# A change to a kernel

A Trainium2 kernel in Tile. Each change is traced through the code before it is run; then its result is given, and at the end why.

## The inputs

From the reference program:

~~~python
D_MODEL = 1024
BATCH = 1
SEQ = 512
DEPTH = 1
PLE_DIM = 256
D_FF = 4 * D_MODEL
EPS = 1e-6
RET_HEADS = 4
RET_DK = 128
RET_DV = 256
RET_CHUNK = 128
RET_QK = RET_HEADS * RET_DK
RET_V = RET_HEADS * RET_DV
ATT_PATTERNS = ((128, 1), (512, 4), (2048, 16))
N_GROUPS = len(ATT_PATTERNS)
ATT_HEADS = 4
ATT_HD = 128
ATT_W = ATT_HEADS * ATT_HD
ROPE_THETA = 10000.0
N_BRANCH = 2
IN_SIZES = (RET_QK, RET_QK, RET_V, RET_V,
            N_GROUPS * ATT_W, N_GROUPS * ATT_W, N_GROUPS * ATT_W,
            N_BRANCH * D_MODEL)
D_IN = int(sum(IN_SIZES))
IN_OFFSETS = tuple(int(o) for o in np.cumsum(IN_SIZES)[:-1])
kernel_name = "hybrid_gated_retention_dilated_attn_block"
_drawn_inputs = setup_inputs
def setup_inputs(seed: int = 0) -> dict:
    key = jax.random.key(seed)
    ks = jax.random.split(key, 20)
    f32 = jnp.float32
    def nrm(k, shape, scale):
        return jax.random.normal(k, shape, f32) * scale
    def gain(k, shape):
        return 1.0 + 0.02 * jax.random.normal(k, shape, f32)
    return {
        "x": nrm(ks[0], (BATCH, SEQ, D_MODEL), 1.0),
        "p": nrm(ks[1], (DEPTH, BATCH, SEQ, PLE_DIM), 1.0),
        "w_in": nrm(ks[2], (DEPTH, D_MODEL, D_IN), D_MODEL ** -0.5),
        "b_gate": nrm(ks[3], (DEPTH, N_BRANCH * D_MODEL), 0.01),
        "g_mix": gain(ks[4], (DEPTH, D_MODEL)),
        "q_gain": gain(ks[5], (DEPTH, N_GROUPS, ATT_HD)),
        "k_gain": gain(ks[6], (DEPTH, N_GROUPS, ATT_HD)),
        "ret_gn": gain(ks[7], (DEPTH, RET_V)),
        "w_ret_out": nrm(ks[8], (DEPTH, RET_V, D_MODEL), RET_V ** -0.5),
        "w_att_out": nrm(ks[9], (DEPTH, ATT_W, D_MODEL), ATT_W ** -0.5),
        "w_o": nrm(ks[10], (DEPTH, D_MODEL, D_MODEL), D_MODEL ** -0.5),
        "g_mlp": gain(ks[11], (DEPTH, D_MODEL)),
        "w_up": nrm(ks[12], (DEPTH, D_MODEL, D_FF), D_MODEL ** -0.5),
        "w_down": nrm(ks[13], (DEPTH, D_FF, D_MODEL), D_FF ** -0.5),
        "g_ple": gain(ks[14], (DEPTH, D_MODEL)),
        "w_ple_proj": nrm(ks[15], (DEPTH, PLE_DIM, D_MODEL), PLE_DIM ** -0.5),
        "w_ple_gate": nrm(ks[16], (DEPTH, D_MODEL, D_MODEL), D_MODEL ** -0.5),
    }
def setup_inputs(seed=0):
    import zlib
    import numpy as np
    out = dict(_drawn_inputs(seed))
    spreads = {}
    factors = {'b_gate': 28.29,
     'g_mix': 4.202,
     'q_gain': 39.781,
     'k_gain': 39.525,
     'ret_gn': 21.755,
     'g_mlp': 12.223,
     'g_ple': 200.0,
     'p': 8.0,
     'w_ple_proj': 8.0,
     'w_ple_gate': 8.0}
    for name, (base, spread) in spreads.items():
        noise = np.random.default_rng([zlib.crc32(name.encode()), seed]).standard_normal(out[name].shape)
        drawn = base * np.exp(spread * noise) if base else spread * noise
        out[name] = __import__('jax').numpy.asarray(drawn.astype(out[name].dtype))
    for name, factor in factors.items():
        out[name] = (out[name] * factor).astype(out[name].dtype)
    return out
~~~

## The kernel

This version passes the check below. Parts that the changes do not touch are left out, as marked.

~~~python
from contextlib import ExitStack
import numpy as np
import concourse.bacc as bacc
import concourse.bass as bass
import concourse.tile as tile
from concourse import mybir
from concourse.bass_utils import run_bass_kernel_spmd
from concourse.masks import make_identity
F32 = mybir.dt.float32
F32R = mybir.dt.float32r
AF = mybir.ActivationFunctionType
ALU = mybir.AluOpType
AX = mybir.AxisListType
P = 128
S = 512
D = 1024
NT = S // P
KD = D // P
DFF = 4 * D
NF = DFF // 512
H = 4
HD = 128
NG = 3
DIL = 4
EPS = 1e-6
SCALE = HD ** -0.5
NEG = -3.0e38
WARM = 7
GG = (2, 4)
RQ, RK, RV, RG = 0, 512, 1024, 2048
AQ, AK, AV = 3072, 4608, 6144
GR, GA = 7680, 8704
def shape_constants():
    f = np.float32
    pos = np.arange(S, dtype=f)
    lin = np.arange(64, dtype=f) * f(1 / 63)
    ret = (1 / (10000.0 ** lin.astype(np.float64)).astype(f)).astype(f)
    rope = np.power(10000.0, (-np.arange(0, HD, 2, dtype=f) / f(HD)).astype(np.float64)).astype(f)
    cst = np.zeros((2, S, 2, HD), f)
    for n, fr in enumerate((rope, ret)):
        ang = (pos[:, None] * fr[None]).astype(np.float64)
        c, s = np.cos(ang).astype(f), np.sin(ang).astype(f)
        cst[n, :, 0] = np.concatenate([c, c], 1)
        cst[n, :, 1] = np.concatenate([-s, s], 1)
    i, j = np.arange(P)[:, None], np.arange(P)[None]
    mask = np.full((P, 4 * P), NEG, f)
    mask[:, 0:P][j >= i] = 0.0
    mask[:, P : 2 * P][j <= i] = 0.0
    mask[:, 2 * P : 3 * P][j <= i] = 0.0
    mask[:, 3 * P :][(j <= i) & ((i - j) % 4 == 0)] = 0.0
    log_g = np.log1p(-np.exp2(-5.0 - np.arange(H, dtype=np.float64)))
    dec = np.zeros((P, 2 * H + 1, P), f)
    for h in range(H):
        dec[:, h] = np.where(i <= j, np.exp(log_g[h] * np.maximum(j - i, 0)) * HD ** -0.5, 0.0)
        dec[:, H + h] = np.exp(log_g[h] * (j + 1))
        dec[:, 2 * H, h] = np.exp(log_g[h] * (P - 1 - i[:, 0])) * HD ** -0.5
    return {"c_rot": cst.reshape(2 * S, 2 * HD), "c_mask": mask, "c_dec": dec.reshape(P, -1)}
CHUNK_DECAY = [float(np.exp(P * np.log1p(-np.exp2(-5.0 - h)))) for h in range(H)]
def R(ap):
    return ap.bitcast(F32R)
class Block:
    def __init__(self, ctx, tc, a):
        self.tc, self.nc, self.a = tc, tc.nc, a
        pool = lambda n, b, **k: ctx.enter_context(tc.tile_pool(name=n, bufs=b, **k))
        self.const = pool("const", 1)
        self.wraw = pool("wraw", 6)
        self.wsp = pool("wsp", 4)
        self.bigp = pool("bigp", 16)
        self.tmpp = pool("tmpp", 12)
        self.tabp = pool("tabp", 4)
        self.sm = pool("sm", 8)
        self.psg = pool("psg", 4, space=bass.MemoryType.PSUM)
        self.psa = pool("psa", 4, space=bass.MemoryType.PSUM)
        self.dram = pool("dram", 1, space=bass.MemoryType.DRAM)
        self.n = 0
        self.ev = 0
        self.clock = 0
        self.queue = []
        self.done = set()
        self.pinned = False
        self.hook = None
        self.differences = {}
        self.plan, self.raws, self.loaded, self.used = [], [], [], 0
    def later(self, lag, fn, key=None):
        self.queue.append((self.clock + lag, fn, key))
    def pop(self, i):
        _, fn, key = self.queue.pop(i)
        fn()
        if key is not None:
            self.done.add(key)
    def tick(self):
        self.clock += 1
        for i, (ready, _, _) in enumerate(self.queue):
            if ready <= self.clock:
                self.pop(i)
                return
    def force(self, key):
        while key not in self.done:
            self.pop(0)
    def nm(self, s):
        self.n += 1
        return f"{s}{self.n}"
    def big(self, s="b"):
        return self.bigp.tile([P, 4, 512], F32, tag="big", name=self.nm(s))
    def tmp(self, s="t"):
        return self.tmpp.tile([P, 512], F32, tag="tmp", name=self.nm(s))
    def small(self, w, s="s"):
        return self.sm.tile([P, w], F32, tag=f"sm{w}", name=self.nm(s))
    def bank(self, s="pa"):
        return self.psa.tile([P, 512], F32, tag="psa", name=self.nm(s))
    def gbank(self, s="pg"):
        return self.psg.tile([P, 512], F32, tag="psg", name=self.nm(s))
    def evac(self, out, in_, scale=None):
        self.ev ^= 1
        if self.ev:
            self.nc.scalar.activation(out, in_, AF.Copy, **({} if scale is None else {"scale": scale}))
        elif scale is not None:
            self.nc.vector.tensor_scalar(out, in_, scale, None, op0=ALU.mult)
        else:
            self.nc.vector.tensor_copy(out, in_)
    AHEAD = 2
    def plan_rows(self, w, c0, nk, r0=0, g0=None):
        for u in range(nk // 2):
            self.plan.append((w[r0 + 256 * u : r0 + 256 * (u + 1), c0 : c0 + 512], None if g0 is None else g0 + 2 * u))
    def plan_seven(self, w, r0):
        q = lambda i, j, u: w[r0 + 512 * i + 256 * u : r0 + 512 * i + 256 * (u + 1), 512 * j : 512 * (j + 1)]
        n = len(self.plan)
        for u in range(2):
            self.plan.append(((q(1, 0, u), q(0, 0, u)), None))
            self.plan.append(((q(0, 1, u), q(1, 1, u)), None))
            self.plan.append((q(1, 1, u), None))
        for u in range(2):
            self.plan.append((q(0, 0, u), None))
        self.differences[n + 7] = [(n + 6 + u, n + 2 + 3 * u) for u in range(2)]
        for u in range(2):
            self.plan.append(((None, n + 6 + u, n + 2 + 3 * u), None))
        for u in range(2):
            self.plan.append(((q(1, 0, u), q(1, 1, u)), None))
        for u in range(2):
            self.plan.append(((q(0, 0, u), q(0, 1, u)), None))
    def plan_cols(self, w, c0, nk):
        for u in range(nk // 4):
            self.plan.append((w[512 * u : 512 * (u + 1), c0 : c0 + 256], None))
    def fetch(self, n):
        while len(self.raws) < min(len(self.plan), n):
            src, g0 = self.plan[len(self.raws)]
            add = None
            if isinstance(src, tuple):
                src, add = src[0], src[1:]
            if src is None:
                self.raws.append((self.raws[add[0]][0], add[1]))
                continue
            raw = self.wraw.tile([P, 1024], F32, tag="raw", name=self.nm("raw"))
            k = src.shape[0] // P
            raw = raw.rearrange("p (k n) -> p k n", k=k)
            rows = lambda v: v.rearrange("(k p) n -> p k n", p=P)
            self.nc.sync.dma_start(raw, rows(src))
            if add is not None:
                self.nc.gpsimd.dma_start(raw, rows(add[0]), accum_op=ALU.add)
            self.raws.append((raw, g0))
    def ahead(self, n):
        while len(self.loaded) < min(len(self.plan), self.used + n):
            i = len(self.loaded)
            self.fetch(i + 1)
            raw, g0 = self.raws[i]
            src = self.plan[i][0]
            if isinstance(src, tuple) and src[0] is None:
                g0 = None
            self.loaded.append(self.split_unit(raw, g0))
            for v, w in self.differences.get(i, ()):
                self.nc.vector.tensor_tensor(self.raws[v][0], self.raws[v][0], self.raws[w][0], op=ALU.subtract)
    def units(self, n):
        self.ahead(n + (0 if self.pinned else self.AHEAD))
        out = self.loaded[self.used : self.used + n]
        self.used += n
        return out
    def split_unit(self, raw, g0):
        nc = self.nc
        k = raw.shape[1]
        hi = self.wsp.tile([P, 1024], F32, tag="whi", name=self.nm("whi")).rearrange("p (k n) -> p k n", k=k)
        lo = self.wsp.tile([P, 1024], F32, tag="wlo", name=self.nm("wlo")).rearrange("p (k n) -> p k n", k=k)
# ... lines 182 to 191 left out
        else:
            for i in range(k):
                g = self.gcol[:, g0 + i : g0 + i + 1]
                self.pin(nc.scalar.activation(R(hi[:, i]), raw[:, i], AF.Copy, scale=g))
                nc.vector.scalar_tensor_tensor(R(lo[:, i]), raw[:, i], g, hi[:, i], op0=ALU.mult, op1=ALU.subtract)
        return R(hi), R(lo)
    def mm3(self, ps, sh, sl, mh, ml, first, last, more=False):
        t = self.nc.tensor
        t.matmul(ps, sh, mh, start=first, stop=False, skip_group_check=more)
        t.matmul(ps, sh, ml, start=False, stop=False, skip_group_check=more)
        t.matmul(ps, sl, mh, start=False, stop=last, skip_group_check=more)
    def rows_gemm(self, act, nk, consume, perm=False, group=2, need=None, halves=False, bank=None):
        banks = [None] * NT
        nu = nk // 2
        for u0 in range(0, nu, group):
            us = self.units(min(group, nu - u0))
            for t in range(NT):
                if need is not None:
                    need(t, u0)
                if u0 == 0:
                    banks[t] = (bank or self.gbank)()
                cols = [slice(0, 512)] if not (halves and t == NT - 1) else [slice(0, 256), slice(256, 512)]
                for c in cols:
                    if c.start:
                        banks[t] = self.gbank()
                    for u, (wh, wl) in enumerate(us):
                        for k in range(2):
                            kk = 2 * (u0 + u) + k
                            sh, sl = self.stat(act, kk, t, perm)
                            self.mm3(banks[t][:, c], sh, sl, wh[:, k, c], wl[:, k, c], kk == 0, kk == nk - 1)
                        if u0 + u < nu - 1:
                            self.tick()
                    if u0 + len(us) == nu:
                        if len(cols) > 1:
                            consume(t, banks[t], c)
                        else:
                            consume(t, banks[t])
                        self.tick()
    def stat(self, act, k, t, perm):
        out = []
        for part in act:
            c = part[k // 4][:, k % 4]
            out.append(R(c.rearrange("p (l r) -> p r l", r=DIL)[:, t] if perm else c[:, t * P : (t + 1) * P]))
        return out
    def cols_gemm(self, act, nk, consume):
        banks = [self.gbank(), self.gbank()]
        nu = nk // 4
        us = self.units(nu)
        for n in range(2):
            for u, (wh, wl) in enumerate(us):
                for k in range(4):
                    kk = 4 * u + k
                    c = slice(n * P, (n + 1) * P)
                    self.mm3(banks[n], wh[:, k, c], wl[:, k, c],
                             R(act[0][kk // 4][:, kk % 4]), R(act[1][kk // 4][:, kk % 4]),
                             kk == 0, kk == nk - 1)
                    if kk == nk - 1:
                        consume(n, banks[n])
                    if k % 2:
                        self.tick()
    def pin(self, ins):
        if self.pinned:
            self.tc.keep_in_program_order(ins)
    def rstd(self, ss, w, count):
        v, r = self.small(w, "v"), self.small(w, "r")
        self.nc.vector.tensor_scalar(v, ss, 1.0 / count, EPS, op0=ALU.mult, op1=ALU.add)
        self.nc.gpsimd.tensor_tensor(r, v, self.mhalf[:, :w], op=ALU.pow)
        return r
    def split_T(self, src, t, gcol, c, dst, bank=None):
        nc = self.nc
        for part in src:
# ... lines 263 to 266 left out
            for k in range(n):
# ... lines 268 to 273 left out
                nc.scalar.activation(R(hi), i, AF.Copy, scale=g)
                nc.vector.scalar_tensor_tensor(R(lo), i, g, hi, op0=ALU.mult, op1=ALU.subtract)
            if gcol is None:
                pv = ps.rearrange("p (k t) -> p k t", k=4)
# ... lines 278 to 281 left out
    def norm_T(self, x, t, goff, dst, key, lag):
        nc = self.nc
        ss = self.small(2, "ss")
        for h in range(2):
            j = self.tmp("j")
            self.pin(nc.scalar.activation(j, x[:, h * 512 : (h + 1) * 512], AF.Square, accum_out=ss[:, h : h + 1]))
        s1 = self.small(1, "s1")
        nc.vector.tensor_tensor(s1, ss[:, 0:1], ss[:, 1:2], op=ALU.add)
        r = self.rstd(s1, 1, D)
        for h in range(2):
            y = self.tmp("y")
            nc.vector.tensor_scalar(y, x[:, h * 512 : (h + 1) * 512], r, None, op0=ALU.mult)
            gain = None if goff is None else lambda k: self.gcol[:, goff + k : goff + k + 1]
            self.later(lag, lambda y=y, h=h: self.split_T([y], t, gain, 4 * h, dst), (key, t, h))
    def gain_row(self, name):
        out = []
        for h in range(2):
            g = self.a[name][0]
            t = self.tabp.tile([P, 512], F32, tag="tab", name=self.nm("gr"))
            self.nc.sync.dma_start(t, bass.AP(tensor=g.tensor, offset=g.offset + 512 * h, ap=[[0, P], [1, 512]]))
            out.append(t)
        return out
    def gain_T(self, x, t, h, gain, dst, key, lag, bank=None):
        y = x[:, h * 512 : (h + 1) * 512]
        if gain is not None:
            y = self.tmp("y")
            self.nc.vector.tensor_tensor(y, x[:, h * 512 : (h + 1) * 512], gain[h], op=ALU.mult)
        self.later(lag, lambda: self.split_T([y], t, None, 4 * h, dst, bank), (key, t, h))
    def mean_squares(self, x, v):
        nc = self.nc
        ss = self.small(2, "ss")
        for h in range(2):
            j = self.tmp("j")
            nc.scalar.activation(j, x[:, h * 512 : (h + 1) * 512], AF.Square, accum_out=ss[:, h : h + 1])
        s1 = self.small(1, "s1")
        nc.vector.tensor_tensor(s1, ss[:, 0:1], ss[:, 1:2], op=ALU.add)
        nc.vector.tensor_scalar(v, s1, 1.0 / D, EPS, op0=ALU.mult, op1=ALU.add)
    def new_act(self, nbig, s):
        return ([self.big(s + "h") for _ in range(nbig)], [self.big(s + "l") for _ in range(nbig)])
    def setup(self):
        nc, a = self.nc, self.a
        self.gcol = self.const.tile([P, 40], F32, name="gcol")
        xr = [self.big("xr") for _ in range(2)]
        self.x_cols = [xr[k // 4][:, k % 4] for k in range(KD)]
        for u in range(KD // 2):
            src, _ = self.plan[u]
            raw = self.wraw.tile([P, 1024], F32, tag="raw", name=self.nm("raw")).rearrange("p (k n) -> p k n", k=2)
# ... lines 329 to 344 left out
        self.ident = self.const.tile([P, P], F32, name="ident")
# ... lines 346 to 352 left out
        self.mhalf = self.const.tile([P, H], F32, name="mhalf")
        nc.gpsimd.memset(self.mhalf, -0.5)
    def load_tables(self):
        nc, a = self.nc, self.a
        self.rot_c = self.big("rotc")
        rc = self.rot_c.rearrange("p (s u) (v e) -> p s (u v) e", s=2, v=2)
        self.rc = rc
        self.mg = self.big("mg")
        self.mask = self.mg[:, 0]
        self.gains = self.mg.rearrange("p a b -> p (a b)")[:, 512:].rearrange("p (g n e) -> p g n e", g=NG, n=4)
        self.rot_rows(0)
        self.gain_rows(0, 1)
    def rot_rows(self, s):
        self.nc.sync.dma_start(self.rc[:, s], self.a["c_rot"][s * S : (s + 1) * S].rearrange("(t p) e -> p t e", p=P))
    def gain_rows(self, g0, g1):
        g, w = self.a["rot_gains"], 4 * HD
        self.nc.sync.dma_start(self.gains[:, g0:g1].rearrange("p g n e -> p (g n e)"),
                               bass.AP(tensor=g.tensor, offset=g.offset + w * g0, ap=[[0, P], [1, w * (g1 - g0)]]))
    def load_rest(self):
        self.nc.sync.dma_start(self.mask, self.a["c_mask"])
        self.gain_rows(1, NG)
        self.rot_rows(1)
    def first_panel(self, consume, tables):
        nc = self.nc
        self.hT = self.new_act(2, "h")
        us = []
        def split_x(k):
            g = self.gcol[:, k : k + 1]
            h, l = (part[k // 4][:, k % 4] for part in self.hT)
            self.pin(nc.scalar.activation(R(h), self.x_cols[k], AF.Copy, scale=g))
            nc.vector.scalar_tensor_tensor(R(l), self.x_cols[k], g, h, op0=ALU.mult, op1=ALU.subtract)
# ... lines 384 to 390 left out
        def part(t, k):
            wh, wl = us[k // 2]
            sh, sl = self.stat(self.hT, k, t, False)
            self.mm3(banks[t], sh, sl, wh[:, k % 2], wl[:, k % 2], k == 0, k == KD - 1)
# ... lines 395 to 416 left out
    def embed_load(self):
        self.pT = self.big("pT")
        self.p_raw = self.big("praw")[:, 0:2]
        self.nc.sync.dma_start(self.p_raw, self.a["p_cols"].rearrange("(k p) t -> p k t", p=P))
    def embed_split(self):
        nc, pT, raw = self.nc, self.pT, self.p_raw
        hi, lo = pT[:, 0:2], pT[:, 2:4]
        nc.scalar.activation(R(hi), raw, AF.Copy)
        nc.vector.tensor_tensor(R(lo), raw, hi, op=ALU.subtract)
    def embed(self):
        nc = self.nc
        hi, lo = self.pT[:, 0:2], self.pT[:, 2:4]
        self.pp_dram = self.dram.tile([S, D], F32, name="pp_dram", tag="pp_dram")
        for half in range(2):
            def store(t, ps):
                o = self.tmp("pp")
                self.evac(o, ps)
                nc.sync.dma_start(self.pp_dram[t * P : (t + 1) * P, 512 * half : 512 * (half + 1)], o)
            self.rows_gemm(([hi], [lo]), 2, store, bank=self.bank)
    def token_squares(self):
        nc = self.nc
        ss = self.ss_x = self.small(NT, "ss")
        for t in range(NT):
            j = self.big("j").rearrange("p a b -> p (a b)")[:, :D] if t == 0 else j
            self.tc.keep_in_program_order(
                nc.scalar.activation(j, self.x_tiles[t], AF.Square, accum_out=ss[:, t : t + 1]))
    def token_factors(self):
        nc, ss = self.nc, self.ss_x
        v = self.small(NT, "v")
        self.r = self.const.tile([P, NT], F32, name="r")
        nc.vector.tensor_scalar(v, ss, 1.0 / D, EPS, op0=ALU.mult, op1=ALU.add)
        self.floor = self.const.tile([P, NT], F32, name="floor")
        nc.vector.tensor_scalar(self.floor, v, EPS, None, op0=ALU.mult)
        nc.gpsimd.tensor_tensor(self.r, v, self.mhalf[:, :NT], op=ALU.pow)
        d = self.r_dram = self.dram.tile([S, 1], F32, name="r_dram", tag="r_dram")
        nc.sync.dma_start(d.rearrange("(t p) c -> p (t c)", p=P), self.r)
        self.r_perm = self.const.tile([P, NT], F32, name="r_perm")
        nc.sync.dma_start(self.r_perm, d.rearrange("(l r) c -> l (r c)", r=DIL))
    def spread_factors(self):
        self.r_free = self.tabp.tile([P, S], F32, tag="tab", name="r_free")
        self.nc.sync.dma_start(self.r_free, self.r_dram.rearrange("t c -> c t").to_broadcast([P, S]))
    def rotate(self, zn, C, Sn):
        nc = self.nc
        t1, t2, o = self.tmp("ro"), self.tmp("ro"), self.tmp("ro")
        v4 = lambda ap: ap.rearrange("p (h e) -> p h e", h=H)
        bc = lambda ap, w: ap.unsqueeze(1).to_broadcast([P, H, w])
        nc.vector.tensor_tensor(v4(t1), v4(zn), bc(C, HD), op=ALU.mult)
        for half in range(2):
            o0, i0 = half * 64, 64 - half * 64
            nc.vector.tensor_tensor(v4(t2)[:, :, o0 : o0 + 64], v4(zn)[:, :, i0 : i0 + 64],
                                    bc(Sn[:, o0 : o0 + 64], 64), op=ALU.mult)
        nc.vector.tensor_tensor(o, t1, t2, op=ALU.add)
        return o
    def heads_T(self, rots, perm, lag):
        out = self.big("hT")
        def head(h):
            ps = self.bank("ph")
            for t in range(NT):
                self.nc.tensor.transpose(ps[:, t * P : (t + 1) * P], rots[t][:, h * HD : (h + 1) * HD], self.ident)
            if perm:
                self.evac(out[:, h].rearrange("p (r l) -> p r l", r=DIL), ps.rearrange("p (l r) -> p r l", r=DIL))
            else:
                self.evac(out[:, h], ps)
        for h in range(H):
            self.later(lag, lambda h=h: head(h))
        return out
    def tables(self, g, n):
        C = self.tabp.tile([P, NT, HD], F32, tag="tab", name=self.nm("C"))
        Sn = self.tabp.tile([P, NT, HD], F32, tag="tab", name=self.nm("S"))
        for o, part, gi in ((C, 0, 2 * n), (Sn, 1, 2 * n + 1)):
            ins = self.nc.vector.tensor_tensor(
                o, self.rc[:, 0, :, part * HD : (part + 1) * HD],
                self.gains[:, g, gi].unsqueeze(1).to_broadcast([P, NT, HD]), op=ALU.mult)
            if g == 0:
                self.tc.keep_in_program_order(ins)
        return C, Sn
    def att_proj(self, g, n):
        nc = self.nc
        lazy = g == 0 and n == 0
        tabs = [] if lazy else [self.tables(g, n)]
        rots, factors = [], []
        def consume(t, ps):
            ss, v, r = self.small(H, "ss"), self.small(H, "v"), self.small(H, "r")
            j = self.tmp("j")
            for h in range(H):
                c = slice(h * HD, (h + 1) * HD)
                nc.scalar.activation(j[:, c], ps[:, c], AF.Square, accum_out=ss[:, h : h + 1])
            C, Sn = tabs[0]
            rots.append(self.rotate(ps, C[:, t], Sn[:, t]))
            if lazy and t == 0:
                self.token_factors()
            nc.vector.tensor_scalar(v, ss, 1.0 / HD, self.floor[:, t : t + 1], op0=ALU.mult, op1=ALU.add)
            nc.gpsimd.tensor_tensor(r, v, self.mhalf[:, :H], op=ALU.pow)
            if t:
                scale(t - 1)
            factors.append(r)
            if t == NT - 1:
                scale(t)
        def scale(t):
            o = rots[t].rearrange("p (h e) -> p h e", h=H)
            nc.vector.tensor_tensor(o, o, factors[t].unsqueeze(2).to_broadcast([P, H, HD]), op=ALU.mult)
        if lazy:
            self.first_panel(consume, lambda: tabs.append(self.tables(g, n)))
        else:
            self.rows_gemm(self.hT, KD, consume)
        return self.heads_T(rots, g > 0, 16 if lazy else 12)
    def v_proj(self, perm):
        v = self.big("v")
        r = self.r_perm if perm else self.r
        self.rows_gemm(self.hT, KD, lambda t, ps: self.evac(v[:, t], ps, r[:, t : t + 1]), perm=perm)
        return v
    def softmax(self, sc, w, nh, mask, m, l):
        nc = self.nc
        s, e = self.tmp("sm"), self.tmp("se")
        sv = s[:, : nh * w].rearrange("p (h e) -> p h e", h=nh)
        nc.vector.tensor_tensor(sv, sc[:, : nh * w].rearrange("p (h e) -> p h e", h=nh),
                                mask.unsqueeze(1).to_broadcast([P, nh, w]), op=ALU.add)
        nc.vector.tensor_reduce(m, sv, axis=AX.X, op=ALU.max)
        nb = self.small(nh, "nb")
        nc.vector.tensor_scalar(nb, m, -SCALE, None, op0=ALU.mult)
        for h in range(nh):
            c = slice(h * w, (h + 1) * w)
            nc.scalar.activation(e[:, c], s[:, c], AF.Exp, bias=nb[:, h : h + 1], scale=SCALE,
                                 accum_out=l[:, h : h + 1])
        return e
    def transpose4(self, e):
        ps = self.bank("pe")
        for k in range(4):
            self.nc.tensor.transpose(ps[:, k * P : (k + 1) * P], e[:, k * P : (k + 1) * P], self.ident)
        pT = self.tmp("pT")
        self.evac(pT, ps)
        return pT
    def attention(self, g):
        nc = self.nc
        if g == 0:
            with self.tc.manual_schedule(engines={nc.scalar.engine, nc.vector.engine}):
                qT = self.att_proj(g, 0)
                self.load_rest()
                kT = self.att_proj(g, 1)
        else:
            qT, kT = self.att_proj(g, 0), self.att_proj(g, 1)
        v = self.v_proj(g > 0)
        oT = self.big("oT")
        st = self.const.tile([P, NT, 2, H], F32, name=f"st{g}")
        def scores(r):
# ... lines 562 to 565 left out
            if not wide:
                sc = self.bank("sc")
                for h in range(H):
                    nc.tensor.matmul(sc[:, h * P : (h + 1) * P], qT[:, h, rs], kT[:, h, rs], start=True, stop=True)
                es.append(self.softmax(sc, P, H, self.mask[:, 128 * (g + 1) : 128 * (g + 2)], m, l))
            else:
                for hp in range(2):
                    sc = self.bank("sc")
                    for h in range(2):
                        nc.tensor.matmul(sc[:, h * 256 : (h + 1) * 256], qT[:, 2 * hp + h, rs],
                                         kT[:, 2 * hp + h, (r - 1) * P : (r + 1) * P], start=True, stop=True)
                    hs = slice(2 * hp, 2 * hp + 2)
                    es.append(self.softmax(sc, 256, 2, self.mask[:, 0:256], m[:, hs], l[:, hs]))
            for e in es:
                self.later(8, lambda e=e: pTs.append(self.transpose4(e)))
            self.later(15, lambda: values(r, wide, pTs), ("att", g, r))
        def values(r, wide, pTs):
            po = self.bank("po")
            for h in range(H):
# ... lines 585 to 589 left out
                for b, (vt, pt) in enumerate(blocks):
                    nc.tensor.matmul(po[:, h * P : (h + 1) * P], v[:, vt, h * HD : (h + 1) * HD], pt,
                                     start=b == 0, stop=b == len(blocks) - 1)
            pv = po.rearrange("p (h i) -> p h i", h=H)
# ... lines 594 to 598 left out
        for r in range(NT):
            self.later(2, lambda r=r: scores(r))
        return oT, st
    def to_strided(self, st):
        nc = self.nc
        d = self.dram.tile([S, 2 * H], F32, name="st_dram", tag="st_dram")
        nc.sync.dma_start(d.rearrange("(a u) c -> u a c", u=P), st.rearrange("p a k h -> p a (k h)"))
        out = self.const.tile([P, NT, 2, H], F32, name="st0p")
        nc.sync.dma_start(out.rearrange("p r k h -> p (r k h)"), d.rearrange("(l r) c -> l (r c)", r=DIL))
        return out
    def merge(self, groups, oh, ol):
        nc = self.nc
        groups[0] = (groups[0][0], self.to_strided(groups[0][1]))
        t3 = lambda s: self.sm.tile([P, NT, H], F32, tag="sm16", name=self.nm(s))
# ... lines 613 to 619 left out
        for g in range(NG):
            d, e, w = t3("d"), t3("e"), t3("w")
            nc.vector.tensor_tensor(d, ms[g], M2, op=ALU.subtract)
            nc.scalar.activation(e, d, AF.Exp, scale=SCALE)
            nc.vector.tensor_tensor(w, e, ls[g], op=ALU.mult)
            es.append(e)
            if den is None:
                den = w
            else:
                n = t3("n")
                nc.vector.tensor_tensor(n, den, w, op=ALU.add)
                den = n
        inv = t3("inv")
        nc.vector.reciprocal(inv, den)
        cs = []
        for g in range(NG):
            c = t3("c")
            nc.vector.tensor_tensor(c, es[g], inv, op=ALU.mult)
            cs.append(c)
        wide = self.tmp("cw")[:, : NG * H * NT]
        for g in range(NG):
            nc.vector.tensor_copy(wide[:, g * H * NT : (g + 1) * H * NT].rearrange("p (h r) -> p r h", h=H), cs[g])
        ps = self.bank("pc")
        nc.tensor.transpose(ps[: NG * H * NT, :P], wide, self.ident)
        turned = self.tmp("ct")[: NG * H * NT, :P]
        nc.scalar.activation(turned, ps[: NG * H * NT, :P], AF.Copy)
        cd = self.dram.tile([NG * H, S], F32, name="c_dram", tag="c_dram")
        nc.sync.dma_start(cd.rearrange("a (r l) -> (a r) l", r=DIL), turned)
        accs, spread = [None] * H, {}
        nat = lambda ap: ap.rearrange("p (l r) -> p r l", r=DIL)
        def load(h, g):
            c = spread[h, g] = self.tmp("cb")
            nc.sync.dma_start(c, cd[g * H + h : g * H + h + 1].to_broadcast([P, S]))
        def weigh(h, g):
            self.force(("att", g, NT - 1))
            t = self.tmp("mt")
            nc.vector.tensor_tensor(t, groups[g][0][:, h], spread.pop((h, g)), op=ALU.mult)
            if g == 0:
                accs[h] = t
                return
            n = self.tmp("mt")
            nc.vector.tensor_tensor(n, accs[h], t, op=ALU.add)
            accs[h] = n
            if g == NG - 1:
                av = n.rearrange("p (r l) -> p r l", r=DIL)
                nc.scalar.activation(R(nat(oh[:, h])), av, AF.Copy)
                nc.vector.tensor_tensor(R(nat(ol[:, h])), av, nat(oh[:, h]), op=ALU.subtract)
        items = [(h, g) for h in range(H) for g in range(NG)]
        for i, (h, g) in enumerate(items):
            if i == 0:
                for p in items[:3]:
                    self.later(4, lambda p=p: load(*p))
            def step(i=i, h=h, g=g):
                weigh(h, g)
                if i + 3 < len(items):
                    load(*items[i + 3])
            self.later(8, step, ("O", h, g))
    def ret_proj(self, extra=None):
        rots = []
        def consume(t, ps):
            z = self.tmp("rz")
            self.nc.scalar.activation(z, ps, AF.Copy, scale=self.r[:, t : t + 1])
            rots.append(self.rotate(z, self.rc[:, 1, t, :HD], self.rc[:, 1, t, HD:]))
            if extra is not None:
                extra(t, rots[t])
        self.rows_gemm(self.hT, KD, consume)
        return self.heads_T(rots, False, 9)
    def retention(self):
        nc = self.nc
        v4 = lambda ap: ap.rearrange("p (h e) -> p h e", h=H)
        inner = self.tabp.tile([P, H, P], F32, tag="tab", name="inner")
        qdec = self.tabp.tile([P, H, P], F32, tag="tab", name="qdec")
        kdec = self.const.tile([P, H], F32, name="kdec")
        for t, o in ((inner, 0), (qdec, H * P)):
            nc.sync.dma_start(t.rearrange("p h e -> p (h e)"), self.a["c_dec"][:, o : o + H * P])
        nc.sync.dma_start(kdec, self.a["c_dec"][:, 2 * H * P : 2 * H * P + H])
        kd, qd = self.big("kd"), self.big("qd")
        def decayed(t, k):
            if t < NT - 1:
                nc.vector.tensor_tensor(v4(kd[:, t]), v4(k), kdec.unsqueeze(2).to_broadcast([P, H, HD]), op=ALU.mult)
        qT = self.ret_proj()
        for h in range(H):
            def cross(h=h):
                v = lambda t: t[:, h, P:].rearrange("p (n i) -> p n i", i=P)
                nc.vector.tensor_tensor(v(qd), v(qT), qdec[:, h].unsqueeze(1).to_broadcast([P, NT - 1, P]), op=ALU.mult)
            self.later(8, cross)
        kT = self.ret_proj(decayed)
        A = ([], [])
        for pr in range(2):
            v = self.v_proj(False)
            G = self.big("G")
            def consume(t, ps):
                s = self.tmp("sg")
                r = self.r[:, t : t + 1]
                nc.scalar.activation(s, ps, AF.Sigmoid, scale=r)
                nc.vector.scalar_tensor_tensor(G[:, t], ps, r, s, op0=ALU.mult, op1=ALU.mult)
            self.rows_gemm(self.hT, KD, consume)
            for part in A:
                part.append(self.big("A"))
            for hh in range(2):
                self.ret_head(2 * pr + hh, (qT, kT, qd, kd), v, G, inner, A)
        return A
    def ret_head(self, h, qk, v, G, inner, A):
        nc = self.nc
        qT, kT, qd, kd = qk
        c = slice((h % 2) * 256, (h % 2) * 256 + 256)
        hs = slice(h * HD, (h + 1) * HD)
        sT, st = [], []
        def scores():
            sc = self.bank("rs")
            for n in range(NT):
                i = slice(n * P, (n + 1) * P)
                nc.tensor.matmul(sc[:, i], kT[:, h, i], qT[:, h, i], start=True, stop=True)
            t = self.tmp("rsT")
            v4 = lambda ap: ap.rearrange("p (n i) -> p n i", n=NT)
            nc.vector.tensor_tensor(v4(t), v4(sc), inner[:, h].unsqueeze(1).to_broadcast([P, NT, P]), op=ALU.mult)
            sT.append(t)
        def state(n):
            ps = self.bank("kv")[:, :256]
            nc.tensor.matmul(ps, kd[:, n, hs], v[:, n, c], start=True, stop=True)
            s = self.tmp("st")[:, :256]
            if n == 0:
                nc.scalar.activation(s, ps, AF.Copy)
            else:
                nc.vector.scalar_tensor_tensor(s, st[-1], CHUNK_DECAY[h], ps, op0=ALU.mult, op1=ALU.add)
            st.append(s)
        def values(i):
            y = self.bank("ry")[:, :256]
            ss = self.small(1, "ss")
            r = slice(i * P, (i + 1) * P)
            nc.tensor.matmul(y, sT[0][:, r], v[:, i, c], start=True, stop=i == 0)
            if i:
                nc.tensor.matmul(y, qd[:, h, r], st[i - 1], start=False, stop=True)
            At = self.tmp("At")
            nc.scalar.activation(At[:, 256:], y, AF.Square, accum_out=ss)
            r = self.rstd(ss, 1, 256)
            nc.vector.scalar_tensor_tensor(At[:, :256], y, r, G[:, i, c], op0=ALU.mult, op1=ALU.mult)
            self.later(3, lambda: self.split_T([At[:, :256]], i, lambda k: self.gcol[:, 8 + k : 9 + k], 2 * h, A),
                       ("A", h, i))
        self.later(0, scores)
        for n in range(NT - 1):
            self.later(0, lambda n=n: state(n))
        for i in range(NT):
            self.later(2, lambda i=i: values(i))
    def load_x(self):
        xb = [self.big("x1") for _ in range(2)]
        self.xs = [xb[t // 2].rearrange("p (t c) n -> p t (c n)", t=2)[:, t % 2] for t in range(NT)]
        for t in range(NT):
            self.nc.sync.dma_start(self.xs[t], self.a["x"][0, t * P : (t + 1) * P])
    def mix(self, A, O):
        nc = self.nc
        U, Z = [[None] * 4, [None] * 4], {}
        self.spread_factors()
        for pair in ((0, 2), (1, 3)):
            parts = {}
            for br, act, nk, bo in (("a", O, H, 24), ("r", A, KD, 16)):
                if pair[0] and br == "r":
                    self.load_x()
                for cc in pair:
                    sg = []
                    def gate(n, ps):
                        s = self.tmp("gs")
                        b = bo + 2 * cc + n
                        nc.vector.tensor_tensor(s, ps, self.r_free, op=ALU.mult)
                        nc.scalar.activation(s, s, AF.Sigmoid, bias=self.gcol[:, b : b + 1])
                        sg.append(s)
                    def branch(n, ps):
                        t = self.tmp("gt")
                        nc.vector.tensor_tensor(t, sg[n], ps, op=ALU.mult)
                        kk = 2 * cc + n
                        if br == "a":
                            parts[kk] = t
                            return
                        j = kk % 4
                        if kk < 4:
                            m = self.tmp("gm")
                            nc.gpsimd.tensor_tensor(m, t, parts[kk], op=ALU.add)
                            z = self.big("z").rearrange("p a (b t) -> p (a b) t", b=2)
                            nc.scalar.activation(z[:, 1], m[:, :256], AF.Copy)
                            Z[j] = z, m[:, 256:]
                        else:
                            z, a21 = Z.pop(j)
                            v = lambda ap: ap.rearrange("p (h t) -> p h t", h=2)
                            nc.vector.tensor_tensor(z[:, 0:8:7], v(t), v(parts[kk]), op=ALU.add)
                            for part, n in zip(U, ("uh", "ul")):
                                part[j] = self.big(n)
                            self.seven_left(z, a21, U, j)
                    self.cols_gemm(self.hT, KD, gate)
                    for h in range(H):
                        if br == "a":
                            self.force(("O", h, NG - 1))
                        else:
                            for i in range(NT):
                                self.force(("A", h, i))
                    self.cols_gemm(act, nk, branch)
        return U
    def plan_mix(self):
        for pair in ((0, 2), (1, 3)):
            for gate, w, nk in ((GA, self.a["w_att_out"][0], H), (GR, self.a["w_ret_out"][0], KD)):
                for cc in pair:
                    self.plan_cols(self.w_in, gate + 256 * cc, KD)
                    self.plan_cols(w, 256 * cc, nk)
    def seven_left(self, z, a21, U, j):
        nc = self.nc
        sub = lambda o, x, y: nc.vector.tensor_tensor(o, x, y, op=ALU.subtract)
        sub(z[:, 2], z[:, 1], z[:, 0])
        sub(z[:, 3:5], z[:, 0:2], z[:, 7:8].to_broadcast([P, 2, 256]))
        sub(z[:, 5], a21, z[:, 7])
        sub(z[:, 6], a21, z[:, 1])
        w = lambda t: t.rearrange("p a b -> p (a b)")[:, : 7 * 256]
        hi, lo, src = w(U[0][j]), w(U[1][j]), z[:, 1:8].rearrange("p a b -> p (a b)")
        nc.scalar.activation(R(hi), src, AF.Copy)
        nc.vector.tensor_tensor(R(lo), src, hi, op=ALU.subtract)
    def seven_gemm(self, U, xs, f, ready):
        nc = self.nc
        LEFT = {1: 3, 2: 4, 3: 0, 4: 6, 5: 1, 6: 5, 7: 2}
        banks = {}
        def product(m, bank, u, first, last):
            (wh, wl), = self.units(1)
            for p in range(2):
                if first and m != 1:
                    banks[bank, p] = self.gbank() if m in (3, 4) else self.bank("pb")
                ps = banks[bank, p]
                for k in range(2):
                    kk = 2 * u + k
                    c = slice(LEFT[m] * 256 + p * P, LEFT[m] * 256 + (p + 1) * P)
                    sh, sl = (R(U[i][kk].rearrange("p a b -> p (a b)")[:, c]) for i in range(2))
                    self.mm3(ps, sh, sl, wh[:, k], wl[:, k], first and k == 0, last and k == 1, m != bank)
                self.tick()
        X = lambda i, j, p: xs[2 * i + p][:, 512 * j : 512 * (j + 1)]
        def acc(i, j, p, v, sign=0):
            t, x = 2 * i + p, X(i, j, p)
            c = sign * NT + t
            nc.vector.scalar_tensor_tensor(x, v, f[:, c : c + 1], x, op0=ALU.mult, op1=ALU.add)
        def done(i, j, p):
            if ready is not None:
                ready(2 * i + p, j, banks.get((1, p)))
# ... lines 857 to 862 left out
        for p in range(2):
            t = self.tmp("m4")
            nc.scalar.activation(t, banks[4, p], AF.Copy)
            m4.append(t)
# ... lines 867 to 877 left out
        for p in range(2):
            nc.vector.tensor_tensor(m4[p], m4[p], banks[1, p], op=ALU.add)
            acc(0, 0, p, m4[p])
            acc(1, 1, p, m4[p])
# ... lines 882 to 892 left out
    def tail(self, mx):
# ... lines 894 to 898 left out
        v2 = self.const.tile([P, NT], F32, name="v2")
        f2 = self.const.tile([P, 2 * NT], F32, name="f2")
        r3 = self.const.tile([P, NT], F32, name="r3")
        one = self.const.tile([P, 2 * NT], F32, name="one")
# ... lines 903 to 905 left out
        def ready(t, j, free):
            late = (t < 2) == (j == 0)
            if not h2:
                h2.extend(self.new_act(2, "h2"))
            self.gain_T(xs[t], t, j, g2, h2, "h2", 2 * j if late else 1 + t // 2,
                        None if late else (lambda s: free) if t < 2 else self.gbank)
            left[t] -= 1
            if not left[t]:
                self.later(9, lambda: self.mean_squares(xs[t], v2[:, t : t + 1]), ("v2", t))
            if (t, j) == (3, 0):
                self.embed_split()
        with self.tc.manual_schedule(engines={nc.scalar.engine, nc.vector.engine}):
# ... lines 918 to 922 left out
            nc.vector.reciprocal(f2[:, :NT], v2)
            nc.vector.tensor_scalar(f2[:, NT:], f2[:, :NT], -1.0, None, op0=ALU.mult)
        h3 = None
        for f in range(NF // 2):
            U = [[self.big("uh") for _ in range(4)], [self.big("ul") for _ in range(4)]]
            Z = {}
            def act(b, j, ps):
                r = self.tmp("ur")
                nc.scalar.activation(r, ps, AF.Relu)
                if b == 0:
                    z = self.big("z").rearrange("p a (b t) -> p (a b) t", b=2)
                    a21 = self.tmp("a21")[:, :256]
                    Z[j] = z, a21
                    nc.scalar.activation(z[:, 1], r[:, :256], AF.Square)
# ... lines 937 to 941 left out
            for jj in range(2):
                for b in range(2):
                    self.cols_gemm(h2, KD, lambda n, ps: act(b, 2 * jj + n, ps))
            ready = None
            if f == NF // 2 - 1:
                h3 = self.new_act(2, "h3")
                halves = [0] * NT
                def ready(t, j, free):
                    late = (t < 2) == (j == 0)
                    self.gain_T(xs[t], t, j, None, h3, "h3", 0 if late else 1 + t // 2,
                                None if late else (lambda s: free) if t < 2 else self.gbank)
                    halves[t] += 1
                    if halves[t] == 2:
                        self.later(3, lambda: factor(t))
                def factor(t):
                    v = self.small(1, "v")
                    self.mean_squares(xs[t], v)
                    nc.gpsimd.tensor_tensor(r3[:, t : t + 1], v, self.mhalf[:, :1], op=ALU.pow)
            if f == NF // 2 - 1:
                order = self.tc.manual_schedule(engines={nc.scalar.engine, nc.vector.engine})
                order.__enter__()
                self.AHEAD = 3
            self.seven_gemm(U, xs, f2, ready)
        pp = [self.big("pp") for _ in range(2)]
        for half in range(2):
            nc.sync.dma_start(pp[half], self.pp_dram[:, 512 * half : 512 * (half + 1)].rearrange(
                "(t p) n -> p t n", p=P))
        out = self.a["out"][0]
        for half in range(2):
            def need(t, u0):
                self.force(("h3", t, 0 if u0 < 2 and half == 0 else 1))
            def fin(t, ps, i=slice(0, 512)):
                s, o = self.tmp("fs"), self.tmp("fo")
                c = slice(half * 512 + i.start, half * 512 + i.stop)
                nc.scalar.activation(s[:, i], ps[:, i], AF.Sigmoid, scale=r3[:, t : t + 1])
                nc.vector.tensor_tensor(o[:, i], s[:, i], pp[half][:, t, i], op=ALU.mult)
                nc.vector.tensor_tensor(s[:, i], o[:, i], xs[t][:, c], op=ALU.add)
                nc.sync.dma_start(out[t * P : (t + 1) * P, c], s[:, i])
            self.rows_gemm(h3, KD, fin, need=need, group=GG[half], halves=half == 1)
        order.__exit__(None, None, None)
    def make_plan(self):
        a, w = self.a, self.w_in
        for g in range(NG):
            for c in (AQ, AK, AV):
                self.plan_rows(w, c + 512 * g, KD)
        for c in (RQ, RK, RV, RG, RV + 512, RG + 512):
            self.plan_rows(w, c, KD)
        self.plan_mix()
        self.plan_seven(a["w_o"][0], 0)
        for half in range(2):
            self.plan_rows(a["w_ple_proj"][0], 512 * half, 2)
        for f in range(NF // 2):
            for jj in range(2):
                for b in range(2):
                    self.plan_cols(a["w_up"][0], 512 * (2 * f + b) + 256 * jj, KD)
            self.plan_seven(a["w_down"][0], 1024 * f)
        for half in range(2):
            self.plan_rows(a["w_ple_gate"][0], 512 * half, KD, g0=32)
    def run(self):
        self.w_in = self.a["w_in"][0]
        self.make_plan()
        self.setup()
        groups = []
        for g in range(NG):
            groups.append(self.attention(g))
        oh, ol = self.big("oh"), self.big("ol")
        self.later(12, lambda: self.merge(groups, oh, ol))
        A = self.retention()
        mx = self.mix(A, ([oh], [ol]))
        self.tail(mx)
        assert self.used == len(self.plan) and not self.queue
_INS = ["x", "w_in", "g_mlp", "w_ret_out", "w_att_out", "w_o", "w_up", "w_down", "w_ple_proj", "w_ple_gate"]
def kernel(**inputs):
    nc = bacc.Bacc("TRN2", target_bir_lowering=False, num_devices=1, dynamic_dma_scratch_size=4096)
    data = {n: np.ascontiguousarray(inputs[n]) for n in _INS}
    data.update(shape_constants())
    qk = []
    for n in ("q_gain", "k_gain"):
        g = inputs[n][0].reshape(NG, 2, HD // 2)
        qk += [g.reshape(NG, HD), g[:, ::-1].reshape(NG, HD)]
    data["rot_gains"] = np.ascontiguousarray(np.stack(qk, 1).reshape(1, -1))
    data["x_cols"] = np.ascontiguousarray(inputs["x"][0].T)
    data["p_cols"] = np.ascontiguousarray(inputs["p"][0, 0].T)
    data["vec_cols"] = np.ascontiguousarray(np.concatenate(
        [inputs[n][0] for n in ("g_mix", "ret_gn", "b_gate", "g_ple")]).reshape(-1, P).T)
    arrays, aps = {}, {}
    for n, v in data.items():
        arrays[f"in_{n}"] = v
        aps[n] = nc.dram_tensor(f"in_{n}", v.shape, mybir.dt.from_np(v.dtype), kind="ExternalInput").ap()
    aps["out"] = nc.dram_tensor("out_0", (1, S, D), F32, kind="ExternalOutput").ap()
# ... lines 1032 to 1034 left out
    r = run_bass_kernel_spmd(nc, [arrays], core_ids=[0])
    return r.results[0]["out_0"]
~~~

## The check

Each version is built for the chip and then run in the instruction-level simulator with its race detector on. The run must end, and the outputs must be finite and agree with the reference within bounds. A version can fail by a data race, a semaphore race, a deadlock, NaN or inf, wrong values, a read of memory that it has not written, or a refusal by the build. The simulator fills memory that was never written with NaN and refuses most reads of bytes that still belong to an earlier tile. Tile gives a tile its slot at its first write; tiles of one tag take their slots in the order in which the code first writes them, while other ready work may be reordered; a deadlock over slots is found when the kernel is built.

## Change 1, to the kernel above

~~~diff
--- before.py
+++ after.py
@@ -54,7 +54,8 @@
         dec[:, h] = np.where(i <= j, np.exp(log_g[h] * np.maximum(j - i, 0)) * HD ** -0.5, 0.0)
         dec[:, H + h] = np.exp(log_g[h] * (j + 1))
         dec[:, 2 * H, h] = np.exp(log_g[h] * (P - 1 - i[:, 0])) * HD ** -0.5
-    return {"c_rot": cst.reshape(2 * S, 2 * HD), "c_mask": mask, "c_dec": dec.reshape(P, -1)}
+    turned = np.ascontiguousarray(cst[1].transpose(1, 2, 0)).reshape(2 * HD, S)
+    return {"c_rot": cst.reshape(2 * S, 2 * HD), "c_turn": turned, "c_mask": mask, "c_dec": dec.reshape(P, -1)}
 CHUNK_DECAY = [float(np.exp(P * np.log1p(-np.exp2(-5.0 - h)))) for h in range(H)]
 def R(ap):
     return ap.bitcast(F32R)
@@ -684,6 +685,21 @@
                 extra(t, rots[t])
         self.rows_gemm(self.hT, KD, consume)
         return self.heads_T(rots, False, 9)
+    def ret_cols(self):
+        nc = self.nc
+        tab = self.rc[:, 0].rearrange("p u e -> p (u e)").rearrange("p (c t) -> p c t", c=2)
+        nc.sync.dma_start(tab, self.a["c_turn"].rearrange("(c p) t -> p c t", c=2))
+        nc.vector.tensor_tensor(tab, tab, self.r_free.unsqueeze(1).to_broadcast([P, 2, S]), op=ALU.mult)
+        out = self.big("qT")
+        def consume(h, ps):
+            t = self.tmp("ro")
+            nc.vector.tensor_tensor(out[:, h], ps, tab[:, 0], op=ALU.mult)
+            for o, i in ((0, 64), (64, 0)):
+                nc.vector.tensor_tensor(t[o : o + 64], ps[i : i + 64], tab[o : o + 64, 1], op=ALU.mult)
+            nc.vector.tensor_tensor(out[:, h], out[:, h], t, op=ALU.add)
+        for c in range(2):
+            self.cols_gemm(self.hT, KD, lambda n, ps: consume(2 * c + n, ps))
+        return out
     def retention(self):
         nc = self.nc
         v4 = lambda ap: ap.rearrange("p (h e) -> p h e", h=H)
@@ -693,16 +709,16 @@
         for t, o in ((inner, 0), (qdec, H * P)):
             nc.sync.dma_start(t.rearrange("p h e -> p (h e)"), self.a["c_dec"][:, o : o + H * P])
         nc.sync.dma_start(kdec, self.a["c_dec"][:, 2 * H * P : 2 * H * P + H])
+        self.spread_factors()
         kd, qd = self.big("kd"), self.big("qd")
         def decayed(t, k):
             if t < NT - 1:
                 nc.vector.tensor_tensor(v4(kd[:, t]), v4(k), kdec.unsqueeze(2).to_broadcast([P, H, HD]), op=ALU.mult)
-        qT = self.ret_proj()
+        qT = self.ret_cols()
         for h in range(H):
-            def cross(h=h):
-                v = lambda t: t[:, h, P:].rearrange("p (n i) -> p n i", i=P)
-                nc.vector.tensor_tensor(v(qd), v(qT), qdec[:, h].unsqueeze(1).to_broadcast([P, NT - 1, P]), op=ALU.mult)
-            self.later(8, cross)
+            v = lambda t, h=h: t[:, h, P:].rearrange("p (n i) -> p n i", i=P)
+            self.later(1, lambda h=h, v=v: nc.vector.tensor_tensor(
+                v(qd), v(qT), qdec[:, h].unsqueeze(1).to_broadcast([P, NT - 1, P]), op=ALU.mult))
         kT = self.ret_proj(decayed)
         A = ([], [])
         for pr in range(2):
@@ -769,7 +785,6 @@
     def mix(self, A, O):
         nc = self.nc
         U, Z = [[None] * 4, [None] * 4], {}
-        self.spread_factors()
         for pair in ((0, 2), (1, 3)):
             parts = {}
             for br, act, nk, bo in (("a", O, H, 24), ("r", A, KD, 16)):
@@ -984,7 +999,9 @@
         for g in range(NG):
             for c in (AQ, AK, AV):
                 self.plan_rows(w, c + 512 * g, KD)
-        for c in (RQ, RK, RV, RG, RV + 512, RG + 512):
+        for c in range(2):
+            self.plan_cols(w, RQ + 256 * c, KD)
+        for c in (RK, RV, RG, RV + 512, RG + 512):
             self.plan_rows(w, c, KD)
         self.plan_mix()
         self.plan_seven(a["w_o"][0], 0)
~~~

### Trace

1. The hunks in order.
- `shape_constants` adds `c_turn`, made from `cst[1]`: `transpose(1, 2, 0)` gives (2, 128, 512), reshaped to (256, 512).
- New `ret_cols` touches `rc[:, 0]`, `r_free`, one "big" tile `qT`, one "tmp" tile per head and psg banks through `cols_gemm`.
- `retention` calls `spread_factors()` there (tag "tab"), replaces `ret_proj()` by `ret_cols()` for q, and queues the qdec products with lag 1 instead of 8.
- `mix` loses its `spread_factors()`.
- `make_plan` swaps one `plan_rows` at RQ for two `plan_cols` calls at RQ and RQ+256.

2. Does `c_turn` reach the kernel? `data.update(shape_constants())` puts it in `data`, and the loop over `data.items()` makes `aps[n]`. The load `"(c p) t -> p c t", c=2` gives p=128 and shape [128, 2, 512]. Chunk c=0 holds rows 0..127, the cosines by head dimension. Chunk c=1 holds the signed sines, with -s in rows 0..63 and +s in 64..127. Contiguity is restored by `ascontiguousarray`.

3. The view `tab`. `rot_c` is [P, 4, 512] and `rc` is "p (s u) (v e) -> p s (u v) e", so [P, 2, 4, 256]. `rc[:, 0]` is [P, 4, 256] with steps 256 and 1, so it merges to 1024 elements and splits into [P, 2, 512]. It covers exactly half s=0. Half s=1, the retention table read by the k projection as `self.rc[:, 1, t, :HD]`, is untouched.

4. Is anything still reading half s=0? Its printed reader is `tables(g, n)`, called when `att_proj` starts. The last such call is `att_proj(2, 1)`, issued inside `attention(2)`, before `retention()`. No queued item reads it. The DMA overwriting it is a write after those Vector reads of one tile, which Tile orders by semaphore.

5. `r_free` moved earlier. Its source `r_dram` is written in `token_factors`, called in group 0's first `consume`, far before. `r_dram` stays a live DRAM tile. Its tag order stays inner, qdec, r_free.
At its first write the four slots may hold C and Sn of (2, 1) plus inner and qdec. The rotations reading C and Sn were issued in `att_proj(2, 1)`, so one slot frees without any later instruction. Afterwards three slots are held. The two `gain_row` tiles need two: one is free, and qdec's is released after the four products. `mix` still finds `self.r_free` set and in the same token order.

6. The weights and matmuls. `plan_cols(w, 256*c, 8)` adds two units of [512, 256] per c, four in all; the removed `plan_rows` added 8//2 = 4. `used == len(plan)` is preserved, and `plan_seven` indexes from its own `len(self.plan)`. In `cols_gemm`, units(2) returns the two halves of K. For c=0, n=0 the stationary is columns 0..127 (head 0); for c=1, n=1 it is columns 384..511 (head 3). The moving side is `hT` with 512 tokens. The result is [head dim, token], one 2 KiB bank. `consume(2 * c + n, ps)` runs inside the call, so the lambda's `c` is current.

7. The arithmetic. The old path formed z = ps·r, then z·C plus z swapped by 64 times Sn. The new path scales both tables by `r_free` (r per token), writes `out = ps·cos·r`, then t[0:64] = ps[64:128]·(-s)·r and t[64:128] = ps[0:64]·s·r, and adds. Sign and swap agree with `o0, i0 = half * 64, 64 - half * 64`. `heads_T` with perm False also gave [dim, token] in natural token order. All 128 rows of `t` are written before the add. The gain is in `hT` already through `split_x`.

8. Operand legality. In `t[o : o + 64] <- ps[i : i + 64], tab[o : o + 64, 1]` the inputs start at partition 64 and 0. The Trainium skill, on the Vector engine, puts the hang and the NCC_IBIR297 refusal on two SBUF inputs with different starts. Here `ps` is PSUM and only `tab` is SBUF, so neither applies; it is also only one PSUM input. The output shares the table's start. Remaining adds have both SBUF inputs at partition 0. Writes are fp32 into SBUF. PE may write bank n=1 while Vector reads bank n=0, which are different banks.

9. Queue order, with clock 0 at the start of the q projection. Ticks: `cols_gemm` gives 2·2·2 = 8 per call, 16 in total; the old `rows_gemm` gave 4 per t, 16. The queue at 0 is four scores (ready 2) and merge (ready 12). Scores run at 2..5, two transposes at 10 and 11, merge at 12, two transposes at 13 and 14, the first load at 16. From 17: values at 17..20, loads at 21 and 22, steps 0..9 at 23..32, the end of the k projection. The printed lags give the same order as before, because the qdec items stand behind the steps. The narrow form of `scores` is taken for group 2; part of that function is left out.

10. The rest of the queue. Steps 10 and 11 run at 33 and 34, the four qdec products at 35..38, the k heads (ready 41) at 41..44. `v_proj` and the gate end at 64, then `ret_head` queues its scores and values. So `qd` is written before `values(i)` with i>0 reads it, and only `[:, h, P:]` is written and read. `qT` itself is written before any item reads it, so the shorter lag cannot overtake a head transpose.

11. Slots. "tmp": four q rotations no longer wait across the k projection, and each new `t` dies at its add. The k phase therefore holds fewer tiles than before. "big": `qT` now takes its slot at about clock 4 rather than 35. Printed live tiles then: hT 4, rot_c 1, mg 1, q, k, v of group 2 3, oT of groups 0 and 1 2, giving 11, and 12 with `qT`. Once scores finish at 5, mg, q and k go; kd, oT of group 2, oh and ol come, reaching at most 12 or 13 of 16. No circular wait forms. psg: each call takes two of four banks, and the queued items use psa.

12. Weighing. No fault was found. The riskiest new access is the overwrite of `rc[:, 0]` by the turned table; it closes on `tables` being called at the start of each `att_proj`, all before `retention`. Next is the half-swapped PSUM read, closed by `tab` being the only SBUF input. The forecast is that the version passes, with the residual doubt in builder rules about shifted partitions.

Verdict before the run: it passes the check (chance of passing: 87 in 100).

### Result

The version passed the check. It also gave the right result on a Trainium2 chip.

## Why change 1 passed

A near version read memory that it had not written, or went out of bounds:

~~~text
RuntimeError: Attempt to read data for sbuf tensor qd459_2226 (id: 386) accessed memory that's potentially conflicting with
  - hT378_1810 (line 105, 
~~~

From that version to this one:

~~~diff
--- before.py
+++ after.py
@@ -717,5 +717,5 @@
         qT = self.ret_cols()
         for h in range(H):
-            v = lambda t: t[:, h, P:].rearrange("p (n i) -> p n i", i=P)
+            v = lambda t, h=h: t[:, h, P:].rearrange("p (n i) -> p n i", i=P)
             self.later(1, lambda h=h, v=v: nc.vector.tensor_tensor(
                 v(qd), v(qT), qdec[:, h].unsqueeze(1).to_broadcast([P, NT - 1, P]), op=ALU.mult))
~~~

It holds because each deferred qdec product carries its own head number. The easiest place to break is `self.later(1, ...)`: the products run after the `for h in range(H)` loop has ended, at ticks 35 to 38 by the trace's count. By then the loop's `h` is 3. The line that keeps it right is `v = lambda t, h=h: t[:, h, P:].rearrange(...)`, which fixes `h` at definition. `h=h, v=v` on the outer lambda then keeps the matching view.

The near version has `v = lambda t: t[:, h, P:]`. Its outer lambda still freezes `h`, but only for `qdec[:, h]`. All four products therefore write `qd[:, 3, P:]`, and heads 0 to 2 of `qd` get no write. In `values`, for i above 0, `nc.tensor.matmul(y, qd[:, h, r], st[i - 1], ...)` reads them, first with head 0.

The message names a read of `qd459_2226` conflicting with `hT378_1810`. Both names come from `self.big(...)`, here likely a `heads_T` output that held the slot before. The message does not print the reading instruction; the matmul on head 0 is likely. The deciding rules are Python's late binding, in the code, and the check's refusal of a read of an earlier tile's bytes, which the message shows. The removed code bound it by `def cross(h=h)`, with `v` inside that function.

The trace in hindsight. The forecast was right, but the trace passed over the real risk. Step 10 says "only `[:, h, P:]` is written and read" without asking which `h` the deferred view sees; step 6 asked a binding question only for `c` in `ret_cols`. Step 12 ranks the overwrite of `rc[:, 0]` as riskiest and omits the binding. Steps 4 and 12 are false in one detail: they say that `tables` is called at the start of each `att_proj`, but in the lazy first call it is called through the lambda handed to `first_panel`. That call also lies before `retention`, so the conclusion stands. The recount agrees: 16 ticks for q, steps ending at 34, products at 35 to 38, k heads at 41 to 44. Step 9 leans on `scores`, partly left out, for the narrow form in group 2. The result settles the doubt of step 12 about shifted partitions, in the build, the simulator and the chip run. It also shows that the slots of steps 5 and 11 do not deadlock, though it does not confirm the exact counts.

To carry over. When a named deferred function is replaced by a loop lambda given to `later`, check that every helper it calls that reads the loop variable without getting it as an argument, and not only the outer lambda, binds the loop variable at definition, and that each head's slice of the target tile is written before its reader.
